# A change to a kernel

A Trainium2 kernel in Tile for eight cores. Each change is traced through the code before it is run; then its result is given, and at the end why.

## The inputs

From the reference program:

~~~python
D_MODEL = 2048
BATCH = 1
SEQ = 1024
DEPTH = 1
D_MIX = D_MODEL
D_A = D_MIX // 2
CHUNK = 128
A_GROUPS = 8
A_GROUP_W = D_A // A_GROUPS
D_B = D_MIX - D_A
HEAD_DIM = 64
N_Q_HEADS = D_B // HEAD_DIM
N_KV_HEADS = 4
Q_PER_KV = N_Q_HEADS // N_KV_HEADS
D_KV = N_KV_HEADS * HEAD_DIM
WINDOW = 128
BLOCK = WINDOW
ROPE_THETA = 10000.0
NORM_EPS = 1e-5
SPLIT_SIZES = (D_A, D_A, D_A, D_B, D_KV, D_KV, D_B)
D_IN = sum(SPLIT_SIZES)
kernel_name = "hymba_gmlp_swa_sink_adaln"
_first_inputs = setup_float32
_narrow_inputs = setup_float32
~~~

The reference program's inputs, by name, type and shape, before any split over the cores:

~~~text
x: bfloat16 [1, 1024, 2048]
c: bfloat16 [1, 2048]
w_ada: bfloat16 [1, 2048, 6144]
b_ada: bfloat16 [1, 6144]
norm_g: bfloat16 [1, 2048]
w_in: bfloat16 [1, 2048, 5632]
ln_v_g: bfloat16 [1, 1024]
ln_v_b: bfloat16 [1, 1024]
w_spatial: bfloat16 [1, 8, 128, 128]
b_spatial: bfloat16 [1, 8, 128]
sinks: bfloat16 [1, 16]
w_out: bfloat16 [1, 2048, 2048]
w_ada_final: bfloat16 [2048, 4096]
b_ada_final: bfloat16 [4096]
final_norm_g: bfloat16 [2048]
~~~

## The kernel

This version passes the check below. Parts that the changes do not touch are left out, as marked.

~~~python
import numpy as np
import ml_dtypes
from concourse import mybir
import concourse.bass as bass
from concourse.libnrt import ArmIdentity
from concourse.kernels.custom_comms.operand import get_peer_info
AF = mybir.ActivationFunctionType
ALU = mybir.AluOpType
AX = mybir.AxisListType
BF = mybir.dt.bfloat16
F32 = mybir.dt.float32
ALL = ("core_a", "core_b", "hbm")
EPS = 1e-5
def input_shard_spec():
    return {
        "x": (None, None, ALL),
        "norm_g": (None, ALL),
        "final_norm_g": (ALL,),
        "ln_v_g": (None, ALL),
        "ln_v_b": (None, ALL),
        "w_spatial": (None, ALL, None, None),
        "b_spatial": (None, ALL, None),
        "sinks": (None, ALL),
        "w_out": (None, None, ALL),
    }
def _constants():
    ident = np.eye(128, dtype=np.float32)
    rot = np.zeros((128, 128), np.float32)
    for m in range(128):
        d = m % 64
        if d < 32:
            rot[m + 32, m] = -1.0
        else:
            rot[m - 32, m] = 1.0
    rotk = np.zeros((128, 128), np.float32)
    dupk = np.zeros((128, 128), np.float32)
    for m in range(128):
        rotk[:, m] = rot[:, m % 64]
        dupk[m % 64, m] = 1.0
    q = np.arange(128)[:, None]
    j = np.arange(128)[None, :]
    prev = np.where(j > q, 0.0, -1e30)
    cur = np.where(j <= q, 0.0, -1e30)
    mask = np.concatenate([prev, cur], axis=1)
    inv = 10000.0 ** (-np.arange(0, 64, 2, dtype=np.float32) / 64.0)
    ang = np.arange(1024, dtype=np.float32)[None, :] * inv[:, None].astype(np.float32)
    cos = np.tile(np.cos(ang), (4, 1))
    sin = np.tile(np.sin(ang), (4, 1))
    tril_t = (j >= q).astype(np.float32)
    early = np.concatenate([ident, tril_t], axis=1)
    late = np.concatenate([rot, rotk, dupk, mask, cos[:, :512], sin[:, :512], cos[:, 512:], sin[:, 512:]], axis=1)
    return early.astype(ml_dtypes.bfloat16), late.astype(ml_dtypes.bfloat16)
def kernel(tc, ins, outs):
    nc = tc.nc
    early_np, late_np = _constants()
    early_d = nc.inline_tensor(early_np, "early_consts")
    late_d = nc.inline_tensor(late_np, "late_consts")
    out = outs[0][0]
    with tc.sbuf_pool(name="sb", bufs=1) as sb, tc.sbuf_pool(
        name="wk", bufs=2
    ) as wk, tc.tile_pool(name="dr", bufs=1, space=bass.MemoryType.DRAM) as dr, tc.psum_pool(name="acc", bufs=6) as accp, tc.psum_pool(
        name="att", bufs=2
    ) as attp:
        def acc(shape=(128, 512), dt=F32):
            return accp.tile(list(shape), dt, name="acc", tag="acc")
        def att(shape=(128, 512), dt=F32):
            return attp.tile(list(shape), dt, name="att", tag="att")
        ET = mybir.EngineType
        ARMS = 256
# ... lines 70 to 73 left out
        SYNC = mybir.DependencyInfo(mybir.DependencyClass.Sync, mybir.DependencyReason.DATA)
        def after(inst, dep):
            tc.add_manual_dep(inst.ins, dep.ins.name, SYNC, reason="load order")
        ssq_all = sb.tile([128, 9, 8], F32, name="ssq_all")
        nc.vector.memset(ssq_all[:, 8], EPS)
        ss_all = sb.tile([128, 8, 4], F32, name="ss_all")
        h = [[sb.tile([128, 8, 512], BF, name=f"h{hf}{j}") for j in range(2)] for hf in range(2)]
        h00q = h[0][0][:].rearrange("p r f -> p (r f)").rearrange("p (q r f) -> p q r f", q=2, r=8)
        st_all = [sb.tile([128, 8, 8], F32, name=f"st_all{hf}") for hf in range(2)]
        y_all = [[sb.tile([128, 8, 512], BF, name=f"y{hf}{ab}") for ab in range(2)] for hf in range(2)]
        OG = [[0, 1], [2], [3], [4], [5], [6], [7]]
        kvr = [sb.tile([128, 2, 256], BF, name=f"kvr{hf}") for hf in range(2)]
        fs_all = [sb.tile([128, 9, len(g)], F32, name=f"fs_all{i}") for i, g in enumerate(OG)]
        for t in fs_all:
            nc.vector.memset(t[:, 8], EPS)
        ya1 = y_all[1][0][:].rearrange("p r f -> p (r f)").rearrange("p (q r f) -> p q r f", q=2, r=8)
        yb1 = y_all[1][1][:].rearrange("p r f -> p (r f)").rearrange("p (q r f) -> p q r f", q=2, r=8)
        fin = [h[i // 2][i % 2][:].rearrange("p r f -> p (r f)").rearrange("p (r c f) -> p r c f", c=2, r=8) for i in range(4)]
        shared = [ssq_all[:, 0:8], ss_all] + h[0] + h[1] + st_all + y_all[0] + y_all[1] + kvr + [t[:, 0:8] for t in fs_all]
        nsem = 5 + 4 + 2 + 6 + 3 + 2 * len(OG)
        with tc.collective(
            replica_groups=[list(range(8))], shared_outs=[t[:] for t in shared], sems=nsem
        ) as cc, tc.manual_schedule(
            engines={ET.PE, ET.DVE, ET.Activation, ET.SP, ET.Pool}
        ):
            sems = iter(cc.sems)
            bsem = next(sems)
            sources = []
            def bcast(dst, src):
                s = next(sems)
                pat = "R p f -> S p R f"
                inc = cc.remote_dma_broadcast_einops(dst, src, remote_sem=s, repeat=pat, local_sem=bsem)
                sources.append(src)
                trig = cc.last_trigger
                cc.wait_inc(s, inc, acquire=[dst])
                return trig
            obs = []
            kvs = [sb.tile([128, 256], BF, name=f"kvs{hf}") for hf in range(2)]
            ksem = next(sems)
            lsem = next(sems)
            def arm_chip(arm):
                r = arm.logical % 8
                return r, [place[arm.node_id_4, arm.logical - r + q] for q in range(8)]
            def to_peer(hf):
                s = next(sems)
                for arm in tc.SwitchCoreId([ET.Pool], n=ARMS):
                    r, chip = arm_chip(arm)
                    peer = get_peer_info(arm.pa, chip[r ^ 1])
                    cc.remote_dma(
                        kvr[hf][:, r % 2], kvs[hf][:], remote_sem=s, pid=peer.peer_pid,
                        routing_id=peer.peer_routing_id, dma_engine_mask=peer.peer_dma_mask, local_sem=ksem,
                    )
                    nc.gpsimd.tensor_copy(kvr[hf][:, r % 2], kvs[hf][:])
                    inc = bin(get_peer_info(chip[r ^ 1], arm.pa).peer_dma_mask).count("1")
                    cc.wait_inc(s, inc, acquire=[kvr[hf][:, 1 - r % 2]])
            def to_rank0(grp, src):
                s = next(sems)
                last = grp is OG[-1]
                i, c0, n = grp[0] // 2, grp[0] % 2, len(grp)
                for arm in tc.SwitchCoreId([ET.Pool], n=ARMS):
                    r, chip = arm_chip(arm)
                    peer = get_peer_info(arm.pa, chip[0])
                    if r:
                        cc.remote_dma(
                            fin[i][:, r, c0 : c0 + n, :], src, remote_sem=s, pid=peer.peer_pid,
                            routing_id=peer.peer_routing_id, dma_engine_mask=peer.peer_dma_mask, local_sem=lsem,
                        )
                        if last:
                            k_eng = bin(get_peer_info(arm.pa, chip[r ^ 1]).peer_dma_mask).count("1")
                            cc.wait_inc(
                                ksem, 2 * k_eng, acquire_for_writing=[t[:] for t in kvs], block_collective=True
                            )
                            n_eng = bin(peer.peer_dma_mask).count("1")
                            cc.wait_inc(
                                lsem, n_eng * len(OG), acquire_for_writing=[t[:] for t in obs], block_collective=True
                            )
                    else:
                        nc.gpsimd.tensor_copy(fin[i][:, 0, c0 : c0 + n, :], src)
                        if last:
                            k_eng = bin(get_peer_info(arm.pa, chip[1]).peer_dma_mask).count("1")
                            cc.wait_inc(
                                ksem, 2 * k_eng, acquire_for_writing=[t[:] for t in kvs], block_collective=True
                            )
                        inc = sum(bin(get_peer_info(p, arm.pa).peer_dma_mask).count("1") for p in chip[1:])
                        cc.wait_inc(s, inc, acquire=[fin[i][:, 1:, c0 : c0 + n]])
            def store(grp, deps):
                i, c0, n = grp[0] // 2, grp[0] % 2, len(grp)
# ... lines 161 to 174 left out
            wss = sb.tile([128, 16, 2, 256], BF, name="wss", tag="wada")
            wa = ins["w_ada"][0].rearrange("(k p) (t c) -> p k t c", p=128, t=3)
            wl = []
            def load_ss(eng, ep, i):
                kk, t = i // 2 * 4, i % 2
                d = eng.dma_start(out=wss[:, kk : kk + 4, t], in_=wa[:, kk : kk + 4, t, bass.ds(ep * 256, 256)])
                if i >= 4:
                    after(d, wl[max(1, i - 4)])
                wl.append(d)
            for i in range(2):
                load_ss(nc.scalar, apid, i)
            warm = sb.tile([128, 1], F32, name="warm")
            nc.vector.memset(warm[:], 0.0)
            nc.scalar.activation(warm[:], warm[:], AF.Tanh)
            mhalf = sb.tile([128, 8], F32, name="mhalf")
            nc.vector.memset(mhalf[:], -0.5)
            gpid = nc.gpsimd.partition_id()
            vt = sb.tile([8, 128], BF, name="vt")
            bview = ins["b_ada"][0].rearrange("(a p) -> a p", p=128)
            for t in range(3):
                nc.gpsimd.dma_start(out=vt[2 * t : 2 * t + 2], in_=bview[bass.ds(gpid * 2 + 16 * t, 2), :])
            nc.gpsimd.dma_start(out=vt[6:8], in_=ins["norm_g"][0].rearrange("(j p) -> j p", p=128))
            kz = sb.tile([128, 2, 1024], BF, name="kz")
            ones = sb.tile([1, 128], BF, name="ones")
            nc.gpsimd.memset(ones[:], 1.0)
            xs = sb.tile([128, 8, 256], BF, name="xs")
            xr = ins["x"][0].rearrange("(c p) d -> p c d", p=128)
            nc.sync.dma_start(out=xs[:, 0:4], in_=xr[:, 0:4])
            nc.sync.dma_start(out=xs[:, 4:8], in_=xr[:, 4:8])
            cst = sb.tile([128, 256], BF, name="cst")
# ... lines 205 to 207 left out
            ct = sb.tile([16, 128], BF, name="ct")
# ... lines 209 to 212 left out
            ws = sb.tile([128, 128], BF, name="ws")
            lnb = sb.tile([128, 128], BF, name="lnb")
            bsp = sb.tile([1, 128], BF, name="bsp")
            snk = sb.tile([128, 2], BF, name="snk")
            wi = sb.tile([128, 2, 8, 768], BF, name="wi")
# ... lines 218 to 220 left out
            wzb = w_in[:, 4608:5632].rearrange("(r j p) c -> p j r c", p=128, j=2)
            kvo = nc.sync.snap((pid // 2) * 64)
            def load_w(j, r0, r1):
                res = []
                for r in range(r0, r0 + 1 if r1 == 1 else r0):
                    res.append(
                        nc.sync.dma_start(
                            out=wi[:, j, r, 0:512].rearrange("p (g c) -> p g c", c=128),
                            in_=wmain[:, j, r, :, bass.ds(pid * 128, 128)],
                        )
                    )
                for g in range(2):
                    res.append(
                        nc.sync.dma_start(
                            out=wi[:, j, r0:r1, 512 + 64 * g : 576 + 64 * g],
                            in_=wkv[:, j, r0:r1, g, bass.ds(kvo, 64)],
                        )
                    )
                res.append(
                    nc.sync.dma_start(
                        out=wi[:, j, r0:r1, 640:768], in_=wzb[:, j, r0:r1, bass.ds(pid * 128, 128)]
                    )
                )
                for r in range(r0 + 1 if r1 == 1 else r0, r1):
                    res.append(
                        nc.sync.dma_start(
                            out=wi[:, j, r, 0:512].rearrange("p (g c) -> p g c", c=128),
                            in_=wmain[:, j, r, :, bass.ds(pid * 128, 128)],
                        )
                    )
                return res
            l0 = load_w(0, 0, 1)
            ssq = sb.tile([128, 8], F32, name="ssq")
            for c in range(8):
                junk = wk.tile([128, 256], BF, name="junk")
# ... lines 256 to 265 left out
            cth = sb.tile([128, 16], F32, name="cth")
            nc.scalar.activation(cth[:], pc0[:], AF.Tanh, scale=0.5)
            c2 = sb.tile([128, 16], F32, name="c2")
            nc.vector.scalar_tensor_tensor(out=c2[:], in0=cth[:], scalar=1.0, in1=pc0[:], op0=ALU.add, op1=ALU.mult)
            cact = sb.tile([128, 16], BF, name="cact")
            nc.vector.tensor_scalar(cact[:], c2[:], 0.5, None, op0=ALU.mult)
            vT = sb.tile([128, 15], F32, name="vT")
            def vec_cols(lo, tile, n):
                pvt = att((128, 8), BF)
                nc.tensor.transpose(pvt[:, 0:n], tile[:], ident[0:n, 0:n])
                nc.vector.tensor_copy(vT[:, lo : lo + n], pvt[:, 0:n])
            lngf = vT[:, 14:15]
            def rstd_of(dst, tot, src_all):
                nc.vector.tensor_reduce(
                    out=tot, in_=src_all.rearrange("p r e -> p e r"), axis=AX.X, op=ALU.add
                )
                nc.gpsimd.tensor_tensor(out=dst, in0=tot, in1=mhalf[:, 0 : tot.shape[1]], op=ALU.pow)
            rstd = sb.tile([128, 8], F32, name="rstd")
            xtot = sb.tile([128, 8], F32, name="xtot")
            xn = [sb.tile([128, 4, 256], BF, name=f"xn{hf}", tag=f"qk{hf}") for hf in range(2)]
            nc.vector.tensor_reduce(
                out=xtot[:], in_=ssq_all[:].rearrange("p r e -> p e r"), axis=AX.X, op=ALU.add
            )
            def x_rstd(lo, hi):
                nc.gpsimd.tensor_tensor(
                    out=rstd[:, lo:hi], in0=xtot[:, lo:hi], in1=mhalf[:, 0 : hi - lo], op=ALU.pow
                )
            def x_norm(lo, hi):
                for c in range(lo, hi):
                    nc.vector.tensor_scalar(xn[c // 4][:, c % 4], xs[:, c], rstd[:, c : c + 1], None, op0=ALU.mult)
            pm = att((128, 4))
            def ss_gemv(lo, hi):
                for k in range(lo, hi):
                    for tj in range(4):
                        t, j = tj // 2, tj % 2
                        nc.tensor.matmul(
                            pm[:, tj : tj + 1],
                            wss[:, k, t, j * 128 : j * 128 + 128],
                            cact[:, k : k + 1],
                            start=(k == 0 and tj == 0),
                            stop=(k == 15 and tj == 3),
                        )
            hs = [[sb.tile([128, 512], BF, name=f"hs{hf}{j}") for j in range(2)] for hf in range(2)]
            def make_h(hf, j):
                pt = att((128, 512), BF) if hf else acc((128, 512), BF)
                for c4 in range(4):
                    nc.tensor.transpose(
                        pt[:, c4 * 128 : c4 * 128 + 128], xn[hf][:, c4, j * 128 : j * 128 + 128], ident
                    )
                nc.vector.tensor_copy(hs[hf][j][:, 0:256], pt[:, 0:256])
                return nc.scalar.copy(hs[hf][j][:, 256:512], pt[:, 256:512])
            def scale_h(hf, j, r, eng, q=0):
                t = h[hf][j][:, r, :] if (hf, j) != (0, 0) else h00q[:, q, r, :]
                if eng is nc.scalar:
                    nc.scalar.activation(
                        t, t, AF.Identity, scale=ss_all[:, r, 2 + j : 3 + j], bias=ss_all[:, r, j : j + 1]
                    )
                    return
                eng.tensor_scalar(
                    t, t, ss_all[:, r, 2 + j : 3 + j], ss_all[:, r, j : j + 1], op0=ALU.mult, op1=ALU.add
                )
# ... lines 327 to 345 left out
            ss = sb.tile([128, 4], F32, name="ss")
            shf, scl = ss[:, 0:2], ss[:, 2:4]
            nc.vector.tensor_tensor(out=scl, in0=pm[:, 2:4], in1=vT[:, 2:4], op=ALU.add)
            nc.vector.scalar_tensor_tensor(out=scl, in0=scl, scalar=1.0, in1=vT[:, 6:8], op0=ALU.add, op1=ALU.mult)
            ss_done = nc.vector.tensor_tensor(out=shf, in0=pm[:, 0:2], in1=vT[:, 0:2], op=ALU.add)
            bcast(ss_all[:], ss[:])
            bcast(h00q[:, 1], hs[0][0][:, 256:512])
            nc.gpsimd.memset(kz[0:64, 1], 0.0)
            nc.gpsimd.memset(kz[64:128, 0], 0.0)
            vt2 = sb.tile([7, 128], BF, name="vt2")
# ... lines 356 to 377 left out
            l4 = load_w(1, 6, 8)
            lcst = sb.tile([128, 2688], BF, name="lcst")
            l5 = nc.sync.dma_start(out=lcst[:, 0:1664], in_=late_d[:, 0:1664])
            rotM, rotkM, dupkM = lcst[:, 0:128], lcst[:, 128:256], lcst[:, 256:384]
            maskM = lcst[:, 384:640]
            cosT = [lcst[:, 640:1152], lcst[:, 1664:2176]]
            sinT = [lcst[:, 1152:1664], lcst[:, 2176:2688]]
            l6 = nc.sync.dma_start(out=lcst[:, 1664:2688], in_=late_d[:, 1664:2688])
            after(l6, l5)
            wgt = sb.tile([128, 16, 256], BF, name="wgt")
            wo = sb.tile([128, 16, 256], BF, name="wo")
            wfn = sb.tile([128, 16, 2, 256], BF, name="wfn", tag="wada")
# ... lines 390 to 392 left out
            def ld(out_, in_):
                d = nc.sync.dma_start(out=out_, in_=in_)
                after(d, ll[-2])
                ll.append(d)
            def late_final(ks):
                for k in ks:
                    for t in range(2):
                        ld(wfn[:, k : k + 8, t], wf[:, k : k + 8, t, bass.ds(pid * 256, 256)])
            def late_loads(dep):
                ll.extend((dep, dep))
                for k in (0, 8):
                    ld(wgt[:, k : k + 8], wa[:, k : k + 8, 2, bass.ds(pid * 256, 256)])
                for k in (0, 8):
                    ld(wo[:, k : k + 8], wov[:, k : k + 8])
                late_final((0,))
            sink = sb.tile([128, 2], F32, name="sink")
            nsink = sb.tile([128, 2], F32, name="nsink")
            spT = sb.tile([128, 128], BF, name="spT")
            C = sb.tile([128, 128], F32, name="C")
            def spatial_consts():
                nc.vector.tensor_copy(sink[:], snk[:])
                nc.vector.tensor_scalar(nsink[:], snk[:], -1.0, None, op0=ALU.mult)
                vec_cols(8, vt2, 7)
                pw = att((128, 128), BF)
                nc.tensor.transpose(pw[:], ws[:], ident)
                nc.vector.tensor_tensor(out=spT[:], in0=pw[:], in1=trilT, op=ALU.mult)
            def spatial_consts2():
                pc = att((128, 128))
                nc.tensor.matmul(pc[:], lnb[:], spT[:], start=True, stop=False)
                nc.tensor.matmul(pc[:], ones[:], bsp[:], start=False, stop=True)
                nc.vector.tensor_copy(C[:], pc[:])
            PASS = {"u": (0, 128), "za": (256, 384), "q": (384, 512), "kv": (512, 640), "zb": (640, 768)}
            KORD = [(0, r) for r in range(8)] + [(1, r) for r in range(8)]
            def mm_kv(ps, hf, i):
                j, r = KORD[i]
                a, b = PASS["kv"]
                t = h[hf][j]
                if (hf, j) == (0, 0):
                    rhs = h00q[:, bass.ds(par, 1), r, :]
                else:
                    rhs = t[:, r, bass.ds(par * 256, 256)]
                nc.tensor.matmul(ps[:, 0:256], wi[:, j, r, a:b], rhs, start=(i == 0), stop=(i == 15))
            def mm_t(ps, name, hf, i, qs=(0, 1)):
                j, r = KORD[i]
                a, b = PASS[name]
                if name == "kv":
                    if 1 in qs:
                        mm_kv(ps, hf, i)
                    return
                if (hf, j) == (0, 0):
                    for q in qs:
                        nc.tensor.matmul(
                            ps[:, q * 256 : q * 256 + 256], wi[:, j, r, a:b], h00q[:, q, r, :],
                            start=(i == 0 and q == 0), stop=False,
                        )
                    return
                nc.tensor.matmul(ps[:], wi[:, j, r, a:b], h[hf][j][:, r, :], start=(i == 0), stop=(i == 15))
            def mm_va(ps, hf, i, c4):
                j, r = KORD[i]
                nc.tensor.matmul(
                    ps[:, c4, :],
                    h[hf][j][:, r, c4 * 128 : c4 * 128 + 128]
                    if (hf, j) != (0, 0)
                    else h00q[:, c4 // 2, r, c4 % 2 * 128 : c4 % 2 * 128 + 128],
                    wi[:, j, r, 128:256],
                    start=(i == 0 and (c4 == 0 or hf == 1)),
                    stop=(i == 15 and (c4 == 3 or hf == 1)),
                )
            qr = sb.tile([128, 1024], BF, name="qr", tag="qk0")
            vrow = sb.tile([128, 8, 64], BF, name="vrow")
            raws = {}
            def raw_copy(nm, hf, p):
                if nm == "kv":
                    nc.scalar.copy(kvs[hf][:], p[:, 0:256])
                    to_peer(hf)
                    raws[nm, hf] = kvr[hf][:].rearrange("p a b -> p (a b)")
                    return
                raw = wk.tile([128, 512], BF, name=f"{nm}raw", bufs=1)
                nc.scalar.copy(raw[:], p[:])
                raws[nm, hf] = raw
            def rope_q(hf):
                cs = slice(hf * 512, hf * 512 + 512)
                raw = raws["q", hf]
                pr = att()
                nc.tensor.matmul(pr[:], rotM, raw[:], start=True, stop=True)
                t1 = wk.tile([128, 512], BF, name="rt1")
                nc.vector.tensor_tensor(out=t1[:], in0=pr[:], in1=sinT[hf], op=ALU.mult)
                t2 = wk.tile([128, 512], BF, name="rt2")
                eng = nc.gpsimd if hf else nc.vector
                eng.tensor_tensor(out=t2[:], in0=raw[:], in1=cosT[hf], op=ALU.mult)
                eng.tensor_tensor(out=qr[:, cs], in0=t1[:], in1=t2[:], op=ALU.add)
            def rope_kv(hf):
                cs = slice(hf * 512, hf * 512 + 512)
                raw = raws["kv", hf]
                pr = att()
                nc.tensor.matmul(pr[:], rotkM, raw, start=True, stop=True)
                t1 = wk.tile([128, 512], BF, name="rt1")
                nc.vector.tensor_tensor(out=t1[:], in0=pr[:], in1=sinT[hf], op=ALU.mult)
                pd = att()
                nc.tensor.matmul(pd[:], dupkM, raw, start=True, stop=True)
                t2 = wk.tile([128, 512], BF, name="rt2")
                nc.vector.tensor_tensor(out=t2[:], in0=pd[:], in1=cosT[hf], op=ALU.mult)
                for hh in range(2):
                    pp = slice(64 * hh, 64 * hh + 64)
                    (nc.gpsimd if hf and hh else nc.vector).tensor_tensor(
                        out=kz[pp, hh, cs], in0=t1[pp], in1=t2[pp], op=ALU.add
                    )
            def v_rows(hf):
                raw = raws["kv", hf]
                pv = att((128, 4, 64), BF)
                for c4 in range(4):
                    nc.tensor.transpose(
                        pv[:, c4, :], raw[64:128, c4 * 128 : c4 * 128 + 128], ident[64:128, 64:128]
                    )
                nc.scalar.copy(vrow[:, hf * 4 : hf * 4 + 4, :], pv[:])
            def silu2(pz, name):
                th = wk.tile([128, 512], BF, name="th", bufs=1)
                nc.scalar.activation(th[:], pz[:], AF.Tanh, scale=0.5)
                sz = wk.tile([128, 512], BF, name=name, bufs=1 if name == "sza" else 2)
                nc.vector.scalar_tensor_tensor(out=sz[:], in0=th[:], scalar=1.0, in1=pz[:], op0=ALU.add, op1=ALU.mult)
                return sz
# ... lines 514 to 516 left out
            def att_s(n):
                rows = slice(n * 128, n * 128 + 128)
                sc = acc((128, 2, 256))
                lo = 0 if n else 128
                for hh in range(2):
                    nc.tensor.matmul(
                        sc[:, hh, lo:256],
                        qr[:, rows],
                        kz[:, hh, n * 128 - 128 + lo : n * 128 + 128],
                        start=True,
                        stop=True,
                    )
                mx = wk.tile([128, 2], F32, name="mx")
                sm = wk.tile([128, 2, 256], F32, name="sm")
                for hh in range(2):
                    nc.vector.tensor_tensor_reduce(
                        out=sm[:, hh, lo:256], in0=sc[:, hh, lo:256], in1=maskM[:, lo:256], scale=1.0, scalar=-1e30,
                        op0=ALU.add, op1=ALU.max, accum_out=mx[:, hh : hh + 1],
                    )
                nm = wk.tile([128, 2], F32, name="nm")
                nc.vector.scalar_tensor_tensor(
                    out=nm[:], in0=mx[:], scalar=-0.125, in1=nsink[:], op0=ALU.mult, op1=ALU.min
                )
                es = wk.tile([128, 2], F32, name="es")
                nc.vector.tensor_tensor(out=es[:], in0=nm[:], in1=sink[:], op=ALU.add)
                P = wk.tile([128, 2, 256], BF, name="P")
                rs = wk.tile([128, 2], F32, name="rs")
                for hh in range(2):
                    nc.scalar.activation(
                        P[:, hh, lo:256], sm[:, hh, lo:256], AF.Exp, bias=nm[:, hh : hh + 1], scale=0.125, accum_out=rs[:, hh : hh + 1]
                    )
                nc.scalar.activation(es[:], es[:], AF.Exp)
                state[n] = (P, rs, es)
            def att_n(n):
                P, rs, es = state[n]
                nc.vector.tensor_tensor(out=rs[:], in0=rs[:], in1=es[:], op=ALU.add)
                nc.vector.reciprocal(rs[:], rs[:])
                lo = 0 if n else 128
                nc.vector.tensor_scalar(P[:, 0, lo:256], P[:, 0, lo:256], rs[:, 0:1], None, op0=ALU.mult)
                nc.vector.tensor_scalar(P[:, 1, lo:256], P[:, 1, lo:256], rs[:, 1:2], None, op0=ALU.mult)
            def att_t(n):
                P = state[n][0]
# ... lines 559 to 563 left out
                PT = wk.tile([128, 4, 128], BF, name="PT")
# ... lines 565 to 570 left out
            def att_v(n):
                hf, n4 = n // 4, n % 4
                PT = state[n]
                jts = (0, 1) if n else (1,)
                if n4 == 0:
                    ybs[hf] = sb.tile([128, 512], BF, name=f"yb{hf}")
                pv = att((128, 128))
                for hh in range(2):
                    for jt in jts:
                        nc.tensor.matmul(
                            pv[64 * hh : 64 * hh + 64, :],
                            vrow[:, n - 1 + jt, :],
                            PT[:, hh * 2 + jt, :],
                            start=(jt == jts[0]),
                            stop=(jt == 1),
                        )
                cl = slice(n4 * 128, n4 * 128 + 128)
# ... lines 588 to 595 left out
            def va_stats(hf, pva):
                st = sb.tile([128, 8], F32, name=f"st{hf}")
                for c4 in range(4):
                    jk = wk.tile([128, 128], BF, name="jk")
                    last = nc.scalar.activation(jk[:], pva[:, c4], AF.Square, accum_out=st[:, 4 + c4 : 5 + c4])
                nc.vector.tensor_reduce(out=st[:, 0:4], in_=pva[:], axis=AX.X, op=ALU.add)
                bcast(st_all[hf][:], st[:])
                gst["pva", hf] = pva
                return last
            def gate_stats(hf):
                tot = wk.tile([128, 8], F32, name="tot")
                nc.vector.tensor_reduce(
                    out=tot[:], in_=st_all[hf][:].rearrange("p r e -> p e r"), axis=AX.X, op=ALU.add
                )
                nc.vector.tensor_scalar(tot[:], tot[:], 1.0 / 1024, None, op0=ALU.mult)
                m2 = wk.tile([128, 4], F32, name="m2")
                nc.vector.tensor_tensor(out=m2[:], in0=tot[:, 0:4], in1=tot[:, 0:4], op=ALU.mult)
                nc.vector.scalar_tensor_tensor(
                    out=m2[:], in0=tot[:, 4:8], scalar=EPS, in1=m2[:], op0=ALU.add, op1=ALU.subtract
                )
                nc.vector.tensor_scalar(m2[:], m2[:], EPS, None, op0=ALU.max)
                rs = wk.tile([128, 4], F32, name="vrs")
                nc.gpsimd.tensor_tensor(out=rs[:], in0=m2[:], in1=mhalf[:, 0:4], op=ALU.pow)
                gst["ms", hf] = (tot, rs)
            def gate_norm(hf):
                tot, rs = gst["ms", hf]
                pva = gst["pva", hf]
                vn = wk.tile([128, 4, 128], BF, name="vn", bufs=1)
                for c4 in range(4):
                    nc.vector.tensor_scalar(
                        vn[:, c4], pva[:, c4], tot[:, c4 : c4 + 1], rs[:, c4 : c4 + 1], op0=ALU.subtract, op1=ALU.mult
                    )
                gst["vn", hf] = vn
            def gate_mm(hf):
                vn = gst["vn", hf]
                ps = acc((128, 4, 128))
                for c4 in range(4):
                    nc.tensor.matmul(ps[:, c4], vn[:, c4], spT[:], start=True, stop=True)
                s = wk.tile([128, 4, 128], BF, name="s", bufs=1)
                for c4 in range(4):
                    nc.vector.scalar_tensor_tensor(
                        out=s[:, c4], in0=ps[:, c4], scalar=lngf, in1=C[:], op0=ALU.mult, op1=ALU.add
                    )
                (nc.vector if hf else nc.gpsimd).tensor_tensor(
                    out=s[:].rearrange("p a b -> p (a b)"), in0=s[:].rearrange("p a b -> p (a b)"),
                    in1=sz["za", hf][:], op=ALU.mult
                )
                gst["s", hf] = s
            def gate_out(hf, u):
                ya = sb.tile([128, 512], BF, name=f"ya{hf}")
                nc.gpsimd.tensor_tensor(
                    out=ya[:], in0=u, in1=gst["s", hf][:].rearrange("p a b -> p (a b)"), op=ALU.mult
                )
                bcast(y_all[hf][0][:], ya[:])
            def gate_out2(u):
                ya = sb.tile([128, 512], BF, name="ya1")
                for q in range(2):
                    cl = slice(q * 256, q * 256 + 256)
                    nc.vector.scalar_tensor_tensor(
                        out=ya[:, cl], in0=u[:, cl], scalar=0.5,
                        in1=gst["s", 1][:].rearrange("p a b -> p (a b)")[:, cl], op0=ALU.mult, op1=ALU.mult
                    )
                    bcast(ya1[:, q], ya[:, cl])
            us = {}
            ORDER = ("q", "va", "zb", "za", "u")
            ps = {nm: (acc((128, 4, 128)) if nm == "va" else acc()) for nm in ORDER}
            ps["kv"] = acc()
            def step(nm, i, qs=(0, 1)):
                if nm == "va":
                    for c4 in range(4):
                        if c4 // 2 in qs:
                            mm_va(ps["va"], 0, i, c4)
                else:
                    mm_t(ps[nm], nm, 0, i, qs)
            STAG = 12
            def scale_i(i):
                j, r = KORD[i]
                for q in (0, 1) if j == 0 else (0,):
                    scale_h(0, j, r, nc.vector, q)
# ... lines 675 to 690 left out
            D, A, P_ = nc.vector, nc.scalar, nc.gpsimd
            ENG2 = (P_, A, P_, A, P_, A, P_, P_)
            for nm in ("kv",) + ORDER:
                for i in range(0 if nm == "kv" else STAG, 16):
                    step(nm, i)
                if nm == "q":
                    raw_copy("q", 0, ps["q"])
                elif nm == "kv":
                    raw_copy("kv", 0, ps["kv"])
                    bcast(h[1][1][:], hs[1][1][:])
                elif nm == "va":
                    for r in (5, 6, 7):
                        scale_h(1, 0, r, P_)
# ... lines 704 to 711 left out
                elif nm == "za":
                    rope_kv(0)
                    sz["za", 0] = silu2(ps["za"], "sza")
                else:
                    us[0] = wk.tile([128, 512], BF, name="uraw", bufs=1)
                    nc.scalar.activation(us[0][:], ps["u"][:], AF.Copy, scale=0.5)
            deferred = []
            def defer(n, fn):
                deferred.append([n, fn])
            vec = sb.tile([128, 4], F32, name="vec")
            bc = sb.tile([128, 512], F32, name="bc")
            gate_b = sb.tile([128, 256], BF, name="gate_b")
            def gemv(pg, k, ws_of):
                n = pg.shape[1]
                for tj in range(n):
                    nc.tensor.matmul(
                        pg[:, tj : tj + 1], ws_of(k, tj), cact[:, k : k + 1],
                        start=(k == 0 and tj == 0), stop=(k == 15 and tj == n - 1),
                    )
            gvec = sb.tile([128, 2], BF, name="gvec")
            gate_d = dr.tile([1, 256], BF, name="gate_d")
            fin_d = dr.tile([1, 512], F32, name="fin_d")
            def gate_ready(pg):
                nc.vector.tensor_tensor(out=gvec[:], in0=pg[:], in1=vT[:, 4:6], op=ALU.add)
                nc.sync.dma_start(out=gate_d[0].rearrange("(e p) -> p e", p=128), in_=gvec[:])
                nc.sync.dma_start(out=gate_b[:], in_=gate_d[:].partition_broadcast(128))
                late_final((8,))
                defer(14, lambda: gate_wo(0, 8))
                defer(27, lambda: gate_wo(8, 16))
            def gate_wo(lo, hi):
                for k in range(lo, hi):
                    nc.gpsimd.tensor_tensor(out=wo[:, k], in0=wo[:, k], in1=gate_b[:], op=ALU.mult)
            def final_ready(pg):
                nc.vector.tensor_tensor(out=vec[:], in0=pg[:], in1=vT[:, 8:12], op=ALU.add)
                nc.vector.scalar_tensor_tensor(
                    out=vec[:, 2:4], in0=vec[:, 2:4], scalar=1.0, in1=vT[:, 12:14], op0=ALU.add, op1=ALU.mult
                )
                nc.sync.dma_start(out=fin_d[0].rearrange("(e p) -> p e", p=128), in_=vec[:])
                nc.sync.dma_start(out=bc[:], in_=fin_d[:].partition_broadcast(128))
            fgr = {}
            def final_stats(gi):
                n = len(OG[gi])
                fr = wk.tile([128, 2], F32, name="fr")
                ftot = wk.tile([128, 2], F32, name="ftot")
                rstd_of(fr[:, 0:n], ftot[:, 0:n], fs_all[gi][:])
                fgr[gi] = fr
            zs = {}
            def final_scale(gi, pos):
                zs[gi] = []
                for po in pos:
                    z = wk.tile([128, 256], F32, name="z", bufs=4)
                    nc.vector.tensor_tensor(
                        out=z[:], in0=po[:], in1=bc[:, 256:512], op=ALU.mult
                    )
                    zs[gi].append(z)
            marks = {}
            def final_send(gi):
                fr = fgr[gi]
                n = len(OG[gi])
                ob = sb.tile([128, n, 256], BF, name=f"ob{gi}")
                obs.append(ob)
                for ci in range(n):
                    nc.vector.scalar_tensor_tensor(
                        out=ob[:, ci], in0=zs[gi][ci][:], scalar=fr[:, ci : ci + 1],
                        in1=bc[:, 0:256], op0=ALU.mult, op1=ALU.add
                    )
                to_rank0(OG[gi], ob[:])
            def out_group(gi):
                grp = OG[gi]
                fs = sb.tile([128, 2], F32, name=f"fs{gi}")
                pos = []
                for ci, c in enumerate(grp):
# ... lines 784 to 801 left out
                    if not on_pe:
                        xo = wk.tile([128, 256], F32, name="xo")
# ... lines 804 to 807 left out
                    jf = wk.tile([128, 256], BF, name="jf")
# ... lines 809 to 821 left out
            def stream():
# ... lines 823 to 836 left out
                raw_copy("kv", 1, pkv)
                for i in range(8, 16):
                    mm_t(pq, "q", 1, i)
                    gemv(pg, i, wg_of)
                    yield
                raw_copy("q", 1, pq)
                defer(9, lambda: rope_q(1))
                defer(13, lambda: rope_kv(1))
                defer(18, lambda: v_rows(1))
                gate_ready(pg)
                p = acc()
                for i in range(16):
                    mm_t(p, "zb", 1, i)
# ... lines 850 to 882 left out
            def fill(n):
                for _ in range(n):
# ... lines 885 to 889 left out
                    for d in list(deferred):
                        d[0] -= 1
                        if d[0] <= 0:
                            deferred.remove(d)
                            d[1]()
                return True
            defer(12, spatial_consts2)
            defer(9, lambda: v_rows(0))
            defer(10, lambda: gate_stats(0))
            defer(16, lambda: gate_norm(0))
            defer(28, lambda: (gate_mm(0), gate_out(0, us[0][:])))
            fill(8)
# ... lines 902 to 911 left out
            while fill(1):
                pass
            cc.wait_inc(
                bsem, nc.gpsimd.remote_dma_broadcast_local_sem_inc * len(sources),
                acquire_for_writing=sources, block_collective=True,
            )
~~~

## The check

Each version is built for the chip and then run in the instruction-level simulator with its race detector on. The run must end, and the outputs must be finite and agree with the reference within bounds. A version can fail by a data race, a semaphore race, a deadlock, NaN or inf, wrong values, a read of memory that it has not written, or a refusal by the build. The simulator fills memory that was never written with NaN and refuses most reads of bytes that still belong to an earlier tile. Tile gives a tile its slot at its first write; tiles of one tag take their slots in the order in which the code first writes them, while other ready work may be reordered; a deadlock over slots is found when the kernel is built.

## Change 1, to the kernel above

~~~diff
--- before.py
+++ after.py
@@ -32,11 +32,6 @@
             rot[m + 32, m] = -1.0
         else:
             rot[m - 32, m] = 1.0
-    rotk = np.zeros((128, 128), np.float32)
-    dupk = np.zeros((128, 128), np.float32)
-    for m in range(128):
-        rotk[:, m] = rot[:, m % 64]
-        dupk[m % 64, m] = 1.0
     q = np.arange(128)[:, None]
     j = np.arange(128)[None, :]
     prev = np.where(j > q, 0.0, -1e30)
@@ -48,13 +43,22 @@
     sin = np.tile(np.sin(ang), (4, 1))
     tril_t = (j >= q).astype(np.float32)
     early = np.concatenate([ident, tril_t], axis=1)
-    late = np.concatenate([rot, rotk, dupk, mask, cos[:, :512], sin[:, :512], cos[:, 512:], sin[:, 512:]], axis=1)
-    return early.astype(ml_dtypes.bfloat16), late.astype(ml_dtypes.bfloat16)
+    late = np.concatenate([rot, mask, cos[:, :512], sin[:, :512], cos[:, 512:], sin[:, 512:]], axis=1)
+    ktab = np.zeros((2, 64, 2, 2, 256), np.float32)
+    for par in range(2):
+        for hf in range(2):
+            rows = slice(hf * 512 + par * 256, hf * 512 + par * 256 + 256)
+            ktab[par, :, hf, 0] = cos[:64, rows]
+            ktab[par, :32, hf, 1] = sin[:32, rows]
+            ktab[par, 32:, hf, 1] = -sin[:32, rows]
+    ktab = ktab.reshape(128, 1024)
+    return [t.astype(ml_dtypes.bfloat16) for t in (early, late, ktab)]
 def kernel(tc, ins, outs):
     nc = tc.nc
-    early_np, late_np = _constants()
+    early_np, late_np, ktab_np = _constants()
     early_d = nc.inline_tensor(early_np, "early_consts")
     late_d = nc.inline_tensor(late_np, "late_consts")
+    ktab_d = nc.inline_tensor(ktab_np, "key_consts")
     out = outs[0][0]
     with tc.sbuf_pool(name="sb", bufs=1) as sb, tc.sbuf_pool(
         name="wk", bufs=2
@@ -82,14 +86,14 @@
         st_all = [sb.tile([128, 8, 8], F32, name=f"st_all{hf}") for hf in range(2)]
         y_all = [[sb.tile([128, 8, 512], BF, name=f"y{hf}{ab}") for ab in range(2)] for hf in range(2)]
         OG = [[0, 1], [2], [3], [4], [5], [6], [7]]
-        kvr = [sb.tile([128, 2, 256], BF, name=f"kvr{hf}") for hf in range(2)]
+        kvd = sb.tile([128, 4, 384], BF, name="kvd")
         fs_all = [sb.tile([128, 9, len(g)], F32, name=f"fs_all{i}") for i, g in enumerate(OG)]
         for t in fs_all:
             nc.vector.memset(t[:, 8], EPS)
         ya1 = y_all[1][0][:].rearrange("p r f -> p (r f)").rearrange("p (q r f) -> p q r f", q=2, r=8)
         yb1 = y_all[1][1][:].rearrange("p r f -> p (r f)").rearrange("p (q r f) -> p q r f", q=2, r=8)
         fin = [h[i // 2][i % 2][:].rearrange("p r f -> p (r f)").rearrange("p (r c f) -> p r c f", c=2, r=8) for i in range(4)]
-        shared = [ssq_all[:, 0:8], ss_all] + h[0] + h[1] + st_all + y_all[0] + y_all[1] + kvr + [t[:, 0:8] for t in fs_all]
+        shared = [ssq_all[:, 0:8], ss_all] + h[0] + h[1] + st_all + y_all[0] + y_all[1] + [kvd] + [t[:, 0:8] for t in fs_all]
         nsem = 5 + 4 + 2 + 6 + 3 + 2 * len(OG)
         with tc.collective(
             replica_groups=[list(range(8))], shared_outs=[t[:] for t in shared], sems=nsem
@@ -108,7 +112,7 @@
                 cc.wait_inc(s, inc, acquire=[dst])
                 return trig
             obs = []
-            kvs = [sb.tile([128, 256], BF, name=f"kvs{hf}") for hf in range(2)]
+            kvs = [sb.tile([128, 384], BF, name=f"kvs{hf}") for hf in range(2)]
             ksem = next(sems)
             lsem = next(sems)
             def arm_chip(arm):
@@ -120,12 +124,12 @@
                     r, chip = arm_chip(arm)
                     peer = get_peer_info(arm.pa, chip[r ^ 1])
                     cc.remote_dma(
-                        kvr[hf][:, r % 2], kvs[hf][:], remote_sem=s, pid=peer.peer_pid,
+                        kvd[:, 2 * hf + r % 2], kvs[hf][:], remote_sem=s, pid=peer.peer_pid,
                         routing_id=peer.peer_routing_id, dma_engine_mask=peer.peer_dma_mask, local_sem=ksem,
                     )
-                    nc.gpsimd.tensor_copy(kvr[hf][:, r % 2], kvs[hf][:])
+                    nc.gpsimd.tensor_copy(kvd[:, 2 * hf + r % 2], kvs[hf][:])
                     inc = bin(get_peer_info(chip[r ^ 1], arm.pa).peer_dma_mask).count("1")
-                    cc.wait_inc(s, inc, acquire=[kvr[hf][:, 1 - r % 2]])
+                    cc.wait_inc(s, inc, acquire=[kvd[:, 2 * hf + 1 - r % 2]])
             def to_rank0(grp, src):
                 s = next(sems)
                 last = grp is OG[-1]
@@ -194,7 +198,6 @@
             for t in range(3):
                 nc.gpsimd.dma_start(out=vt[2 * t : 2 * t + 2], in_=bview[bass.ds(gpid * 2 + 16 * t, 2), :])
             nc.gpsimd.dma_start(out=vt[6:8], in_=ins["norm_g"][0].rearrange("(j p) -> j p", p=128))
-            kz = sb.tile([128, 2, 1024], BF, name="kz")
             ones = sb.tile([1, 128], BF, name="ones")
             nc.gpsimd.memset(ones[:], 1.0)
             xs = sb.tile([128, 8, 256], BF, name="xs")
@@ -220,6 +223,7 @@
             wkv = w_in[:, 4096:4608].rearrange("(r j p) (g c) -> p j r g c", p=128, j=2, c=256)
             wzb = w_in[:, 4608:5632].rearrange("(r j p) c -> p j r c", p=128, j=2)
             kvo = nc.sync.snap((pid // 2) * 64)
+            kpar = nc.sync.snap((pid % 2) * 64)
             def load_w(j, r0, r1):
                 res = []
                 for r in range(r0, r0 + 1 if r1 == 1 else r0):
@@ -350,8 +354,6 @@
             ss_done = nc.vector.tensor_tensor(out=shf, in0=pm[:, 0:2], in1=vT[:, 0:2], op=ALU.add)
             bcast(ss_all[:], ss[:])
             bcast(h00q[:, 1], hs[0][0][:, 256:512])
-            nc.gpsimd.memset(kz[0:64, 1], 0.0)
-            nc.gpsimd.memset(kz[64:128, 0], 0.0)
             vt2 = sb.tile([7, 128], BF, name="vt2")
             fview = ins["b_ada_final"].rearrange("(a p) -> a p", p=128)
             for t in range(2):
@@ -375,14 +377,18 @@
             load_w(1, 0, 1)
             load_w(1, 1, 3)
             load_w(1, 3, 6)
+            ktab = sb.tile([64, 2, 2, 256], BF, name="ktab")
+            nc.sync.dma_start(
+                out=ktab[:].rearrange("p a b c -> p (a b c)"), in_=ktab_d[bass.ds(kpar, 64), :]
+            )
             l4 = load_w(1, 6, 8)
-            lcst = sb.tile([128, 2688], BF, name="lcst")
-            l5 = nc.sync.dma_start(out=lcst[:, 0:1664], in_=late_d[:, 0:1664])
-            rotM, rotkM, dupkM = lcst[:, 0:128], lcst[:, 128:256], lcst[:, 256:384]
-            maskM = lcst[:, 384:640]
-            cosT = [lcst[:, 640:1152], lcst[:, 1664:2176]]
-            sinT = [lcst[:, 1152:1664], lcst[:, 2176:2688]]
-            l6 = nc.sync.dma_start(out=lcst[:, 1664:2688], in_=late_d[:, 1664:2688])
+            lcst = sb.tile([128, 2432], BF, name="lcst")
+            l5 = nc.sync.dma_start(out=lcst[:, 0:1408], in_=late_d[:, 0:1408])
+            rotM = lcst[:, 0:128]
+            maskM = lcst[:, 128:384]
+            cosT = [lcst[:, 384:896], lcst[:, 1408:1920]]
+            sinT = [lcst[:, 896:1408], lcst[:, 1920:2432]]
+            l6 = nc.sync.dma_start(out=lcst[:, 1408:2432], in_=late_d[:, 1408:2432])
             after(l6, l5)
             wgt = sb.tile([128, 16, 256], BF, name="wgt")
             wo = sb.tile([128, 16, 256], BF, name="wo")
@@ -459,14 +465,8 @@
                     stop=(i == 15 and (c4 == 3 or hf == 1)),
                 )
             qr = sb.tile([128, 1024], BF, name="qr", tag="qk0")
-            vrow = sb.tile([128, 8, 64], BF, name="vrow")
             raws = {}
             def raw_copy(nm, hf, p):
-                if nm == "kv":
-                    nc.scalar.copy(kvs[hf][:], p[:, 0:256])
-                    to_peer(hf)
-                    raws[nm, hf] = kvr[hf][:].rearrange("p a b -> p (a b)")
-                    return
                 raw = wk.tile([128, 512], BF, name=f"{nm}raw", bufs=1)
                 nc.scalar.copy(raw[:], p[:])
                 raws[nm, hf] = raw
@@ -481,30 +481,28 @@
                 eng = nc.gpsimd if hf else nc.vector
                 eng.tensor_tensor(out=t2[:], in0=raw[:], in1=cosT[hf], op=ALU.mult)
                 eng.tensor_tensor(out=qr[:, cs], in0=t1[:], in1=t2[:], op=ALU.add)
-            def rope_kv(hf):
-                cs = slice(hf * 512, hf * 512 + 512)
-                raw = raws["kv", hf]
-                pr = att()
-                nc.tensor.matmul(pr[:], rotkM, raw, start=True, stop=True)
-                t1 = wk.tile([128, 512], BF, name="rt1")
-                nc.vector.tensor_tensor(out=t1[:], in0=pr[:], in1=sinT[hf], op=ALU.mult)
-                pd = att()
-                nc.tensor.matmul(pd[:], dupkM, raw, start=True, stop=True)
-                t2 = wk.tile([128, 512], BF, name="rt2")
-                nc.vector.tensor_tensor(out=t2[:], in0=pd[:], in1=cosT[hf], op=ALU.mult)
-                for hh in range(2):
-                    pp = slice(64 * hh, 64 * hh + 64)
-                    (nc.gpsimd if hf and hh else nc.vector).tensor_tensor(
-                        out=kz[pp, hh, cs], in0=t1[pp], in1=t2[pp], op=ALU.add
-                    )
-            def v_rows(hf):
-                raw = raws["kv", hf]
-                pv = att((128, 4, 64), BF)
-                for c4 in range(4):
+            def key_rope(hf, p):
+                vraw = wk.tile([128, 256], BF, name="vraw")
+                nc.scalar.copy(vraw[64:128], p[64:128, 0:256])
+                raws["v", hf] = vraw
+                t1 = wk.tile([64, 256], BF, name="kt1")
+                for d in (0, 32):
+                    nc.vector.tensor_tensor(
+                        out=t1[d : d + 32], in0=p[32 - d : 64 - d, 0:256], in1=ktab[32 - d : 64 - d, hf, 1], op=ALU.mult
+                    )
+                t2 = wk.tile([64, 256], BF, name="kt2")
+                nc.vector.tensor_tensor(out=t2[:], in0=p[0:64, 0:256], in1=ktab[:, hf, 0], op=ALU.mult)
+                for d in (0, 64):
+                    nc.vector.tensor_tensor(out=kvs[hf][d : d + 64, 0:256], in0=t1[:], in1=t2[:], op=ALU.add)
+            def value_rows(hf):
+                pv = att((128, 2, 64), BF)
+                for c in range(2):
                     nc.tensor.transpose(
-                        pv[:, c4, :], raw[64:128, c4 * 128 : c4 * 128 + 128], ident[64:128, 64:128]
-                    )
-                nc.scalar.copy(vrow[:, hf * 4 : hf * 4 + 4, :], pv[:])
+                        pv[:, c], raws["v", hf][64:128, c * 128 : c * 128 + 128], ident[64:128, 64:128]
+                    )
+                nc.scalar.copy(kvs[hf][:, 256:384], pv[:].rearrange("p a b -> p (a b)"))
+                to_peer(hf)
+            kvf = kvd[:].rearrange("p a b -> p (a b)")
             def silu2(pz, name):
                 th = wk.tile([128, 512], BF, name="th", bufs=1)
                 nc.scalar.activation(th[:], pz[:], AF.Tanh, scale=0.5)
@@ -519,13 +517,15 @@
                 sc = acc((128, 2, 256))
                 lo = 0 if n else 128
                 for hh in range(2):
-                    nc.tensor.matmul(
-                        sc[:, hh, lo:256],
-                        qr[:, rows],
-                        kz[:, hh, n * 128 - 128 + lo : n * 128 + 128],
-                        start=True,
-                        stop=True,
-                    )
+                    pp = slice(64 * hh, 64 * hh + 64)
+                    if n == 0:
+                        keys = kvd[pp, 0, 0:128]
+                    elif n % 2:
+                        keys = kvd[pp, n // 2, 0:256]
+                    else:
+                        b0 = (n // 2 - 1) * 384 + 128
+                        keys = kvf[pp, b0 : b0 + 512].rearrange("p (a b) -> p a b", b=256)[:, :, 0:128]
+                    nc.tensor.matmul(sc[:, hh, lo:256], qr[pp, rows], keys, start=True, stop=True)
                 mx = wk.tile([128, 2], F32, name="mx")
                 sm = wk.tile([128, 2, 256], F32, name="sm")
                 for hh in range(2):
@@ -579,7 +579,7 @@
                     for jt in jts:
                         nc.tensor.matmul(
                             pv[64 * hh : 64 * hh + 64, :],
-                            vrow[:, n - 1 + jt, :],
+                            kvd[:, (n - 1 + jt) // 2, 256 + (n - 1 + jt) % 2 * 64 : 320 + (n - 1 + jt) % 2 * 64],
                             PT[:, hh * 2 + jt, :],
                             start=(jt == jts[0]),
                             stop=(jt == 1),
@@ -694,10 +694,11 @@
                 for i in range(0 if nm == "kv" else STAG, 16):
                     step(nm, i)
                 if nm == "q":
+                    value_rows(0)
                     raw_copy("q", 0, ps["q"])
+                    bcast(h[1][1][:], hs[1][1][:])
                 elif nm == "kv":
-                    raw_copy("kv", 0, ps["kv"])
-                    bcast(h[1][1][:], hs[1][1][:])
+                    key_rope(0, ps["kv"])
                 elif nm == "va":
                     for r in (5, 6, 7):
                         scale_h(1, 0, r, P_)
@@ -710,7 +711,6 @@
                     for r in (3, 4):
                         scale_h(1, 0, r, A)
                 elif nm == "za":
-                    rope_kv(0)
                     sz["za", 0] = silu2(ps["za"], "sza")
                 else:
                     us[0] = wk.tile([128, 512], BF, name="uraw", bufs=1)
@@ -834,15 +834,14 @@
                         if i >= 8:
                             gemv(pg, k - 8, wg_of)
                     yield
-                raw_copy("kv", 1, pkv)
+                key_rope(1, pkv)
+                defer(3, lambda: value_rows(1))
                 for i in range(8, 16):
                     mm_t(pq, "q", 1, i)
                     gemv(pg, i, wg_of)
                     yield
                 raw_copy("q", 1, pq)
                 defer(9, lambda: rope_q(1))
-                defer(13, lambda: rope_kv(1))
-                defer(18, lambda: v_rows(1))
                 gate_ready(pg)
                 p = acc()
                 for i in range(16):
@@ -894,7 +893,6 @@
                             d[1]()
                 return True
             defer(12, spatial_consts2)
-            defer(9, lambda: v_rows(0))
             defer(10, lambda: gate_stats(0))
             defer(16, lambda: gate_norm(0))
             defer(28, lambda: (gate_mm(0), gate_out(0, us[0][:])))
~~~

### Trace

1. The hunks in order.
   - `_constants`: `rotk`, `dupk` go; `late` shrinks to 2432 columns; `ktab` (128×1024) appears.
   - `kvr` (two tiles) becomes `kvd` [128,4,384], shared; `kvs` widens to 384; `to_peer` indexes `2 * hf + r % 2`.
   - `kz`, its two memsets and `vrow` go; `kpar` and a `ktab` load arrive; `lcst` is re-indexed.
   - `raw_copy` loses its kv branch; `rope_kv`, `v_rows` become `key_rope`, `value_rows` (tags `vraw`, `kt1`, `kt2`, one `att` slot).
   - `att_s` takes `qr[pp, rows]` and keys from `kvd`; `att_v` takes values from `kvd`.
   - Call sites: `key_rope` after kv, `value_rows` and the `h[1][1]` broadcast after q; in `stream`, `defer(3, ...)`.

2. Is the constant table right? `ktab` reshapes to row par*64+p, and `ktab_d[bass.ds(kpar, 64), :]` with kpar = (pid%2)*64 takes one parity. Its rows are hf*512+par*256 onward, the 256 positions that `mm_kv` selects with `par * 256`. For `late`: rot 0:128, mask 128:384, cos 384:896, sin 896:1408, then 1408:1920 and 1920:2432. These equal the new slices, and the two loads meet at 1408.

3. Does `key_rope` compute the rotation? At d=0, t1[0:32] = p[32:64]*ktab[32:64,hf,1], which is -sin times the upper half. At d=32, t1[32:64] = p[0:32]*sin. The old `rot[m + 32, m] = -1.0` and `rot[m - 32, m] = 1.0` say the same. The cosine product covers 64 rows. The sum goes to kvs rows 0:64 and 64:128, so the keys are duplicated.

4. Are the operands legal for VectorE? The first products read one PSUM tensor and one SBUF tensor, both starting at the same quadrant; the add reads t1 and t2, both from partition 0. No instruction has two SBUF inputs in different quadrants, so the hang condition has no first member. Outputs start in another quadrant than the inputs, which the Vector page's model of held instructions allows for. The ScalarE copy reads p[64:128] while VectorE reads p[0:64]: different quadrants of the bank, and Tile also orders same-bank pairs of engines.

5. Who writes kvs[:, 256:384] before it is sent? `value_rows` transposes vraw[64:128], two blocks of 128 positions, into pv (128,2,64), and `nc.scalar.copy(kvs[hf][:, 256:384], ...)` fills the rest. `to_peer(hf)` follows, so all 384 columns have writers. `raws["v", hf]` is set by the earlier `key_rope` in both call orders.

6. Does the exchange still count correctly? One `next(sems)` per half is drawn as before. The engine-mask increments do not depend on width, and `ksem` still receives two sends. Core parity 0 copies to block 2*hf and waits for block 2*hf+1; parity 1 the reverse. Each core issues its send before it waits, so the pair does not wait in a circle. The moved `bcast(h[1][1][:], ...)` stays after `to_peer` on Pool, as in the old order.

7. Are the block indices right in `att_s`? n=0: block 0, columns 0:128, into sc columns 128:256. n=1: block 0, 0:256. n=2: b0=128, kvf 128:640 viewed as 2×256, first 128 of each, giving 128:256 and 384:512; these are chunk 1 and chunk 2. n=6: b0=896, end 1408, inside 1536. n=7: block 3. The moving operand has 2×128 elements for 256 output columns; the printed `mm_kv` passes a three-dimensional `rhs` against a two-dimensional output, though with a size-1 dimension.
   In `att_v`, n=0 with jt=1 reads block 0, columns 256:320; n=7 with jt=1 reads block 3, columns 320:384. Those hold 128 positions by 64 values.

8. What replaced the zeros of `kz`? Formerly each score matmul used `qr[:, rows]` with all 128 partitions and `kz[:, hh, ...]`, zero in the other head's 64 rows. Both heads then used the same full-height tile of the array. Now `pp` is 0:64 for hh=0 and 64:128 for hh=1, so each contracts 64 rows. Arithmetically this is the same product. In the array, though, the TensorE page says the row position follows from where the operands start in SBUF: hh=0 is row tile 0 and hh=1 is row tile 64.

9. Where do these two matmuls write? `sc = acc((128, 2, 256))` in F32 is 2×256×4 = 2048 bytes per partition: exactly one bank. sc[:, 0] is the bank's first half, sc[:, 1] its second, both over 128 partitions, hence all four quadrants. For n=0 they write 128:256 and 384:512 of that bank; for n=1 0:256 and 256:512. The column ranges are disjoint.

10. Is anything ordering them? They are consecutive on the PE queue, with no instruction between in the loop. The Trainium skill, on its PSUM page, says different row tiles may not access one bank at the same time, that software must synchronize them, and that two such writes into one bank × quadrant raise the collision or give wrong sums. Its TensorE page says matmuls on distinct row groups run concurrently, starting about 4 ns apart, while each streams 128 or 256 columns. Completing in order does not separate them. Tile gives two TensorE instructions queue order only, and names this pair as the exception, to be avoided by one PSUM tile per row tile. Here both share one `sc`, and no semaphore stands between. The conflict occurs on each of the eight `att_s` calls.

11. Does `start=True` on the second matmul add harm? It clears the bits of the bank, but neither head accumulates further, so only the simultaneous access matters. In `att_v` the two heads use different column tiles with K=128, which is allowed in one bank. The `value_rows` transposes all start at partition 64, one row tile.

12. Space: removed are kz 4096, vrow 1024, lcst 512; added are kvd 1024, kvs 512, ktab 2048, and vraw, kt1, kt2 at 1024 each. Net growth is 1024 bytes. Parts of `att_t`, `att_v`, `fill`, `out_group`, `store` and `stream` are left out, and nothing above leans on them.

13. Weighing: the data path, the key table and the exchange close. The one fault is the pair of score matmuls from row tiles 0 and 64 into one bank, unordered from `att_s(0)` onward and present on every schedule. The forecast is a PSUM bank conflict reported as a data race. The remaining doubt is whether the detector models row-tile overlap within TensorE.

Verdict before the run: it fails with a data race (chance of passing: 17 in 100).

### Result

The version failed with a data race.

~~~text
concourse.bass_interp.WorkerRaceCondition: Worker process crashed during simulation: 6 (exit code 1)
Worker 6 raised bass_rust.PsumBankConflict: PSUM bank conflict (core 5): PE WRITE(acc_1479) and the earlier PE WRITE(acc_1479) both use PSUM bank 4, partitions 0-31, and nothing orders them: the earlier instruction is PE instruction #552 and engine PE is only synchronized with PE instructions through #518. PSUM collision: two Tensor Engine matmuls from different row tiles (stationary operands at SBUF partitions 0 and 64, tiling mode 64x128) write the same PSUM bank quadrant (partitions 0-127 and 0-127) without ordering. The PE array runs different row tiles of one tiling mode concurrently; on  [cut]
Prior Instruction I-1480 :  PE Matmult wait:S[collective_9_88]>=16 out=[dt.float32@acc_1479_set+128:[[512, 128], [1, 128]]] in=[dt.bfloat16@kvd_121_set:[[1536, 64], [1, 128]], dt.bfloat16@qr_390_set:[[1024, 64], [1, 128]]] start_tensor_calc=True stop_tensor_calc=True tile_size=(64, 128) tile_position=(0, 0) ldweights=False  layer=timed_kernel
Current Instruction I-1481 :  PE Matmult out=[dt.float32@acc_1479_set+384:[[512, 128], [1, 128]]] in=[dt.bfloat16@kvd_121_set+98304:[[1536, 64], [1, 128]], dt.bfloat16@qr_390_set+65536:[[1024, 64], [1, 128]]] start_tensor_calc=True stop_tensor_calc=True tile_size=(64, 128) tile_position=(64, 0) ldweights=False  update:S[PE_88]+=10 layer=timed_kernel
Prior Instruction Traceback:
File "kernel.py", line 902, in kernel
att_s(k)
File "kernel.py", line 528, in att_s
nc.tensor.matmul(sc[:, hh, lo:256], qr[pp, rows], keys, start=True, stop=True)
~~~

## Trying a fix

Steps 8 to 10 found this. I-1480 and I-1481 are the `att_s(0)` matmuls, `tile_position` (0, 0) and (64, 0), both into `acc_1479`, bank 4; PE is synchronized only through #518. Each head needs its own bank; `att` leaves the demand on `acc` unchanged.

~~~diff
--- before.py
+++ after.py
@@ -515,5 +515,5 @@
             def att_s(n):
                 rows = slice(n * 128, n * 128 + 128)
-                sc = acc((128, 2, 256))
+                sc = [acc((128, 256)), att((128, 256))]
                 lo = 0 if n else 128
                 for hh in range(2):
@@ -526,10 +526,10 @@
                         b0 = (n // 2 - 1) * 384 + 128
                         keys = kvf[pp, b0 : b0 + 512].rearrange("p (a b) -> p a b", b=256)[:, :, 0:128]
-                    nc.tensor.matmul(sc[:, hh, lo:256], qr[pp, rows], keys, start=True, stop=True)
+                    nc.tensor.matmul(sc[hh][:, lo:256], qr[pp, rows], keys, start=True, stop=True)
                 mx = wk.tile([128, 2], F32, name="mx")
                 sm = wk.tile([128, 2, 256], F32, name="sm")
                 for hh in range(2):
                     nc.vector.tensor_tensor_reduce(
-                        out=sm[:, hh, lo:256], in0=sc[:, hh, lo:256], in1=maskM[:, lo:256], scale=1.0, scalar=-1e30,
+                        out=sm[:, hh, lo:256], in0=sc[hh][:, lo:256], in1=maskM[:, lo:256], scale=1.0, scalar=-1e30,
                         op0=ALU.add, op1=ALU.max, accum_out=mx[:, hh : hh + 1],
                     )
~~~

Two live tiles never share a bank, so row tiles 0 and 64 now write apart. PSUM stays at 6 + 2 banks, and `att_s` still takes one `acc` slot. The new risk is a deadlock if left-out lines hold both `att` slots across `att_s`, which is unlikely because `att_v` needs one too. The two-block keys of n = 2, 4 and 6 had not been reached in the message and could hide a second fault. Chance of passing: 82 in 100.

The patched version passed the check.

The run confirms the cause, and the patch cures the fault: the two row tiles write separate PSUM tiles, with no order added between them. The forecast's fear about `att` slots was a guess at left-out lines; the build found no deadlock. The chunk-crossing keys also gave values within bounds. The key table and exchange stay. Given up is one of two `att` slots during `att_s`. The patched version was not run on a chip.

## Why change 1 failed

The PSUM page of the Trainium skill gives the rule that decides: different row tiles may not write one bank × quadrant at once, and software must separate them. Before the change both heads contracted all 128 partitions against a zero-padded `kz`, so they shared one row tile.

The hazard is real on a chip too: for such a pair that page measured error 1004 at four or more fp32 columns per matmul, and here there are 128 or 256. This kernel on a chip: not run.

The trace in hindsight. Steps 8 to 10 decided it and hold, and the columns in step 9 recount correctly. Step 6 is false in "Each core issues its send before it waits": `cc.wait_inc` there only declares a count and holds no engine; the reader waits, as I-1480 does with `wait:S[collective_9_88]>=16`. The absence of a circle stands, since no engine in `to_peer` waits there for the peer's data. Step 2's match with `mm_kv` rests on `par`, whose definition is left out. The first result settles the doubt of step 13: the checker models row tiles. The patched version keeps the key table, the exchange and step 7's three-dimensional `keys`, so those build and give values within bounds in the simulator.

To carry over. When a change makes matmuls contract different partition slices, so that they fall into different row tiles of one tiling mode, check that their outputs share no bank × quadrant or that a wait or an explicit drain orders the two writes. In Tile, one PSUM tile for each row tile gives the first; disjoint columns and PE queue order give neither.
